# Expert bias term of the MoE loop moved from FP32 one-hot matmuls to a single float32r matmul over a high/low split bias table, with its staging, signalling and arena layout

A Trainium2 kernel in raw Bass, reviewed for correctness before it was run.

## The reference

~~~python
import math
import jax, jax.numpy as jnp
from jax import lax
import numpy as np
D_MODEL = 1024
BATCH = 1
SEQ = 256
DEPTH = 1
CHUNK = 64
Q_BLOCK = 128
POOL_WINDOWS = (2, 4, 8, 16)
N_POOL_GROUPS = len(POOL_WINDOWS)
POOL_WIDTH = D_MODEL // 2
POOL_GROUP = POOL_WIDTH // N_POOL_GROUPS
N_HEADS = 4
HEAD_DIM = D_MODEL // 16
V_HEAD_DIM = 2 * HEAD_DIM
QK_WIDTH = N_HEADS * 2 * HEAD_DIM
ATTN_WIDTH = N_HEADS * V_HEAD_DIM
ROT_DIM = HEAD_DIM // 4
ROPE_THETA = 500000.0
N_BRANCHES = 2
IN_WIDTH = POOL_WIDTH + 2 * QK_WIDTH + ATTN_WIDTH + N_BRANCHES * D_MODEL
N_EXPERTS = 32
TOP_K = 4
D_EXPERT = D_MODEL
SWIGLU_LIMIT = 7.0
SWIGLU_ALPHA = 1.702
NORM_EPS = 1e-6
kernel_name = "hybrid_pool_diffattn_moe_block"
def rmsnorm(x, g, eps=NORM_EPS):
    xf = x.astype(jnp.float32)
    y = xf * lax.rsqrt(jnp.mean(xf * xf, axis=-1, keepdims=True) + eps)
    return (y * g.astype(jnp.float32)).astype(x.dtype)
def rotary_tables(seq):
    inv_freq = ROPE_THETA ** (-jnp.arange(0, ROT_DIM, 2, dtype=jnp.float32) / ROT_DIM)
    ang = jnp.arange(seq, dtype=jnp.float32)[:, None] * inv_freq[None, :]
    return jnp.cos(ang), jnp.sin(ang)
def apply_partial_rotary(t, cos, sin):
    half = ROT_DIM // 2
    c = cos[None, :, None, None, :].astype(t.dtype)
    s = sin[None, :, None, None, :].astype(t.dtype)
    t1 = t[..., :half]
    t2 = t[..., half:ROT_DIM]
    return jnp.concatenate([t1 * c - t2 * s, t2 * c + t1 * s, t[..., ROT_DIM:]], axis=-1)
def multiscale_pool(u, w_grp, scale):
    b, s, _ = u.shape
    uf = u.astype(jnp.float32)
    count = jnp.arange(1, s + 1, dtype=jnp.float32)[None, :, None]
    outs = []
    for gi, w in enumerate(POOL_WINDOWS):
        ug = uf[..., gi * POOL_GROUP:(gi + 1) * POOL_GROUP]
        c = jnp.cumsum(ug, axis=1)
        c_lag = jnp.pad(c, ((0, 0), (w, 0), (0, 0)))[:, :s]
        mean = (c - c_lag) / jnp.minimum(count, float(w))
        outs.append(mean - ug)
    p = jnp.stack(outs, axis=2).astype(u.dtype)
    y = jnp.einsum('bsgc,gcd->bsgd', p, w_grp).reshape(b, s, POOL_WIDTH)
    return y * scale
def diff_attention(q, k, v, lam):
    s = q.shape[1]
    sm_scale = HEAD_DIM ** -0.5
    chunk_id = jnp.arange(s) // CHUNK
    outs = []
    for i in range(s // Q_BLOCK):
        lo, hi = i * Q_BLOCK, (i + 1) * Q_BLOCK
        qb = q[:, lo:hi]
        kb = k[:, :hi]
        vb = v[:, :hi]
        sc = jnp.einsum('bqhmd,bkhmd->bhmqk', qb, kb).astype(jnp.float32) * sm_scale
        mask = chunk_id[lo:hi, None] >= chunk_id[None, :hi]
        sc = jnp.where(mask[None, None, None], sc, -jnp.inf)
        p = jax.nn.softmax(sc, axis=-1)
        a = p[:, :, 0] - lam * p[:, :, 1]
        outs.append(jnp.einsum('bhqk,bkhd->bqhd', a.astype(v.dtype), vb))
    return jnp.concatenate(outs, axis=1)
def moe_ffn(h, router_w, router_b, w_gate, b_gate, w_up, b_up, w_down, b_down):
    b, s, d = h.shape
    t = h.reshape(-1, d)
    logits = (t @ router_w + router_b).astype(jnp.float32)
    top_v, top_i = lax.top_k(logits, TOP_K)
    top_p = jax.nn.softmax(top_v, axis=-1)
    comb = jnp.sum(jax.nn.one_hot(top_i, N_EXPERTS, dtype=jnp.float32) * top_p[..., None], axis=1)
    comb = comb.astype(h.dtype)
    out = jnp.zeros_like(t)
    for e in range(N_EXPERTS):
        g = jnp.minimum(t @ w_gate[e] + b_gate[e], SWIGLU_LIMIT)
        u = jnp.clip(t @ w_up[e] + b_up[e], -SWIGLU_LIMIT, SWIGLU_LIMIT)
        act = (u + 1.0) * (g * jax.nn.sigmoid(SWIGLU_ALPHA * g))
        out = out + comb[:, e:e + 1] * (act @ w_down[e] + b_down[e])
    return out.reshape(b, s, d)
def setup_inputs(seed: int = 0) -> dict:
    key = jax.random.key(seed)
    ks = jax.random.split(key, 26)
    f32 = jnp.float32
    nrm = lambda k, shape, sc: jax.random.normal(k, shape, f32) * sc
    L, D, E, F = DEPTH, D_MODEL, N_EXPERTS, D_EXPERT
    return {
        "x": nrm(ks[0], (BATCH, SEQ, D), 1.0),
        "mix_norm_g": 1.0 + nrm(ks[1], (L, D), 0.05),
        "w_in": nrm(ks[2], (L, D, IN_WIDTH), D ** -0.5),
        "b_branch_gate": nrm(ks[3], (L, N_BRANCHES * D), 0.02),
        "pool_w": nrm(ks[4], (L, N_POOL_GROUPS, POOL_GROUP, POOL_GROUP), POOL_GROUP ** -0.5),
        "pool_scale": 1.0 + nrm(ks[5], (L, POOL_WIDTH), 0.1),
        "pool_up": nrm(ks[6], (L, POOL_WIDTH, D), POOL_WIDTH ** -0.5),
        "q_norm_g": 1.0 + nrm(ks[7], (L, HEAD_DIM), 0.05),
        "k_norm_g": 1.0 + nrm(ks[8], (L, HEAD_DIM), 0.05),
        "lambda_q1": nrm(ks[9], (L, HEAD_DIM), 0.1),
        "lambda_k1": nrm(ks[10], (L, HEAD_DIM), 0.1),
        "lambda_q2": nrm(ks[11], (L, HEAD_DIM), 0.1),
        "lambda_k2": nrm(ks[12], (L, HEAD_DIM), 0.1),
        "subln_g": 1.0 + nrm(ks[13], (L, V_HEAD_DIM), 0.05),
        "attn_up": nrm(ks[14], (L, ATTN_WIDTH, D), ATTN_WIDTH ** -0.5),
        "w_out": nrm(ks[15], (L, D, D), D ** -0.5),
        "ffn_norm_g": 1.0 + nrm(ks[16], (L, D), 0.05),
        "router_w": nrm(ks[17], (L, D, E), D ** -0.5),
        "router_b": nrm(ks[18], (L, E), 0.01),
        "exp_w_gate": nrm(ks[19], (L, E, D, F), D ** -0.5),
        "exp_b_gate": nrm(ks[20], (L, E, F), 0.02),
        "exp_w_up": nrm(ks[21], (L, E, D, F), D ** -0.5),
        "exp_b_up": nrm(ks[22], (L, E, F), 0.02),
        "exp_w_down": nrm(ks[23], (L, E, F, D), F ** -0.5),
        "exp_b_down": nrm(ks[24], (L, E, D), 0.02),
    }
def reference(x, mix_norm_g, w_in, b_branch_gate, pool_w, pool_scale, pool_up, q_norm_g, k_norm_g,
              lambda_q1, lambda_k1, lambda_q2, lambda_k2, subln_g, attn_up, w_out, ffn_norm_g,
              router_w, router_b, exp_w_gate, exp_b_gate, exp_w_up, exp_b_up, exp_w_down, exp_b_down):
    b, s, d = x.shape
    cos, sin = rotary_tables(s)
    o_q = POOL_WIDTH
    o_k = o_q + QK_WIDTH
    o_v = o_k + QK_WIDTH
    o_g = o_v + ATTN_WIDTH
    for l in range(DEPTH):
        h = rmsnorm(x, mix_norm_g[l])
        proj = h @ w_in[l]
        u_pool = proj[..., :o_q]
        q = proj[..., o_q:o_k].reshape(b, s, N_HEADS, 2, HEAD_DIM)
        k = proj[..., o_k:o_v].reshape(b, s, N_HEADS, 2, HEAD_DIM)
        v = proj[..., o_v:o_g].reshape(b, s, N_HEADS, V_HEAD_DIM)
        gates = jax.nn.sigmoid(proj[..., o_g:] + b_branch_gate[l])
        g_pool, g_attn = gates[..., :d], gates[..., d:]
        y_pool = multiscale_pool(u_pool, pool_w[l], pool_scale[l]) @ pool_up[l]
        q = apply_partial_rotary(rmsnorm(q, q_norm_g[l]), cos, sin)
        k = apply_partial_rotary(rmsnorm(k, k_norm_g[l]), cos, sin)
        lam_init = 0.8 - 0.6 * math.exp(-0.3 * l)
        lam = (jnp.exp(jnp.sum(lambda_q1[l].astype(jnp.float32) * lambda_k1[l].astype(jnp.float32)))
               - jnp.exp(jnp.sum(lambda_q2[l].astype(jnp.float32) * lambda_k2[l].astype(jnp.float32)))
               + lam_init)
        o = diff_attention(q, k, v, lam)
        o = rmsnorm(o, subln_g[l]) * (1.0 - lam_init)
        y_attn = o.reshape(b, s, ATTN_WIDTH) @ attn_up[l]
        merged = g_pool * y_pool + g_attn * y_attn
        x = x + merged @ w_out[l]
        h2 = rmsnorm(x, ffn_norm_g[l])
        x = x + moe_ffn(h2, router_w[l], router_b[l], exp_w_gate[l], exp_b_gate[l],
                        exp_w_up[l], exp_b_up[l], exp_w_down[l], exp_b_down[l])
    return x
_drawn_inputs = setup_inputs
def setup_inputs(seed=0):
    import zlib
    import numpy as np
    out = dict(_drawn_inputs(seed))
    spreads = {}
    factors = {'b_branch_gate': 3.16,
     'lambda_k1': 5.419,
     'exp_b_gate': 7.054,
     'exp_b_up': 8.0,
     'exp_b_down': 6.691}
    for name, (base, spread) in spreads.items():
        noise = np.random.default_rng([zlib.crc32(name.encode()), seed]).standard_normal(out[name].shape)
        drawn = base * np.exp(spread * noise) if base else spread * noise
        out[name] = __import__('jax').numpy.asarray(drawn.astype(out[name].dtype))
    for name, factor in factors.items():
        out[name] = (out[name] * factor).astype(out[name].dtype)
    return out
~~~

## The kernel before

This version passed the check below.

Parts that the change does not touch are left out, as marked.

~~~python
from contextlib import ExitStack
import numpy as np
import concourse.bass as bass
from concourse import mybir
ALU = mybir.AluOpType
ACT = mybir.ActivationFunctionType
AX = mybir.AxisListType
F32 = mybir.dt.float32
F32R = mybir.dt.float32r
BF16 = mybir.dt.bfloat16
I32 = mybir.dt.int32
U32 = mybir.dt.uint32
P = 128
D = 1024
S = 256
NT = S // P
NC = D // P
HEADS, HD, VD = 4, 64, 128
QK = HEADS * 2 * HD
POOLW = 512
NG = 4
PAD = 16
CHUNK = 64
ROT = HD // 4
E = 32
TOPK = 4
F = 1024
EPS = 1e-6
LIMIT, ALPHA = 7.0, 1.702
LAM_INIT = 0.8 - 0.6
MASKED = -1e30
HALF = 512
SLOTS = 8
PIECE = NC * HALF
BLOCK = 64
ROUNDS = S // BLOCK
UNROLL = 4
STEPS = E // UNROLL
PIECES_PER_EXPERT = 6
ARENA = 16400
C_IDENT, C_TRI, C_ONES, C_IOTA, C_INV, C_COS, C_SIN, C_WIDTH = 0, 128, 256, 384, 448, 512, 528, 544
R_MIXG, R_BGATE, R_PSCALE, R_SUBLN, R_FFNG, R_ROWS = 0, 8, 24, 28, 29, 37
# ... lines 43 to 56 left out
def build(nc, A, consts, out):
    with ExitStack() as ctx:
        def sb(name, shape, dt=F32):
            return ctx.enter_context(nc.sbuf_tensor(name, shape, dt))
        def sem(name):
            return ctx.enter_context(nc.semaphore(name))
        ps = ctx.enter_context(nc.psum_tensor("ps", [P, 8, HALF], F32))
        with ExitStack() as same_place:
            ring_r = [same_place.enter_context(nc.sbuf_tensor(f"ring_r{k}", [P, PIECE], F32R)) for k in range(SLOTS)]
# ... lines 66 to 72 left out
        with nc.sbuf_tensor("arena_r", [P, ARENA], F32R) as arena_r:
# ... lines 74 to 90 left out
        kT = part(HEADS * S).rearrange("p (h s) -> p h s", h=HEADS)
        places["gate"] = taken[0]
        gate = part(2 * NC * S).rearrange("p (c s) -> p c s", c=2 * NC)
        vtok = part(NT * 512).rearrange("p (t c) -> p t c", t=NT)
        places["u"] = taken[0]
        uT = part(NG * (S + PAD)).rearrange("p (g s) -> p g s", g=NG)
        places["p"] = taken[0]
        pT = part(NG * S).rearrange("p (g s) -> p g s", g=NG)
        sums = part(2 * (S + PAD)).rearrange("p (b s) -> p b s", b=2)
# ... lines 100 to 104 left out
        def pair(hi, lo, chunks):
            return tuple(arena_r[:, a:a + chunks * S].rearrange("p (c s) -> p c s", c=chunks) for a in (hi, lo))
        o_split = pair(places["q"], places["k"], HEADS)
        y_split = pair(places["u"], places["p"], NG)
        m_split = pair(places["gate"], places["gate"] + NC * S, NC)
        prow = otok_flat[:, 0:P]
        lamv = otok_flat[:, P:P + 4 * HD].rearrange("p (i d) -> p i d", i=4)
        squares = prob.rearrange("p b m s -> p b (m s)")
        junk = gate[:, NC:, :].rearrange("p (t c) s -> p t (c s)", t=NT)
        first_end = taken[0]
        gq = part(HD)
        gk = part(HD)
        poolw = part(NG * P).rearrange("p (g d) -> p g d", g=NG)
        rw = part(NC * E).rearrange("p (c e) -> p c e", c=NC)
        rb = part(E)
        h2 = hT.rearrange("p c s -> p (c s)").rearrange("p (t d) -> p t d", t=NT)
        taken[0] = NC * S
        x2T = part(NC * S).rearrange("p (c s) -> p c s", c=NC)
        h_in = part(2 * NC * BLOCK).rearrange("p (b c h s) -> p b c h s", b=2, c=4, h=2)
        h_got = part(HALF)
        g1 = part(HALF)
        sig = part(HALF)
        gs = part(HALF)
        u1 = part(HALF)
        act_out = part(HALF)
        actT = part(NC * BLOCK).rearrange("p (c h s) -> p c h s", c=4, h=2)
        y_e = part(HALF)
        pickT = part(S)
        pick = part(2 * NT * BLOCK).rearrange("p (b t s) -> p b t s", b=2, t=NT)
        pickw = part(2 * NT * 2 * BLOCK).rearrange("p (b t h s) -> p b t h s", b=2, t=NT, h=2)
        this_e = part(2 * 3 * BLOCK).rearrange("p (b k s) -> p b k s", b=2, k=3)
        bias_rows = part(D)
        rank_tab = part(NT * (ROUNDS + 1) * E).rearrange("p (t n) -> p t n", t=NT)
        comb_tab = part(NT * (ROUNDS + 1) * E).rearrange("p (t n) -> p t n", t=NT)
        places["eq4"] = taken[0]
        eq4 = part(NT * TOPK * E).rearrange("p (t k e) -> p t k e", t=NT, k=TOPK)
        eq4w = part(NT * TOPK * E).rearrange("p (t k e) -> p t k e", t=NT, k=TOPK)
        logit = part(NT * E).rearrange("p (t e) -> p t e", t=NT)
        chosen = part(NT * E).rearrange("p (t e) -> p t e", t=NT)
        combf = part(NT * E).rearrange("p (t e) -> p t e", t=NT)
        ranks = part(NT * E).rearrange("p (t e) -> p t e", t=NT)
        junk2 = (actT.rearrange("p c h s -> p (c h s)"),
                 arena[:, places["eq4"]:places["eq4"] + HALF])
        logitT = g1[:, 0:S]
        assert taken[0] <= first_end, (taken[0], first_end)
        top = sb("top", [P, NT, 8])
        topi = sb("topi", [P, NT, 8], U32)
        topf = sb("topf", [P, NT, 8])
        topw = sb("topw", [P, NT, TOPK])
        junk_o = sb("junk_o", [P, VD])
        scrap = sb("scrap", [P, 2])
        mask_q = sb("mask_q", [1, P], BF16)
        mask_k = sb("mask_k", [1, CHUNK], BF16)
        zrow = sb("zrow", [1, HALF], BF16)
        rounds_i = sb("rounds_i", [1, 1], I32)
        ss = small[:, 0:2]
        rstd = small[:, 2:4]
        qss = small[:, 8:40].rearrange("p (i g) -> p i g", i=4)
        qrs = small[:, 40:72].rearrange("p (i g) -> p i g", i=4)
        lam2 = small[:, 136:138]
# ... lines 165 to 176 left out
        ropeb = sb("ropeb", [P, 8, 16])
        params = ([(gq, A["q_norm_g"][0:1, :].broadcast_to([P, HD])), (gk, A["k_norm_g"][0:1, :].broadcast_to([P, HD]))]
                  + [(lamv[:, i, :], A[n][0:1, :].broadcast_to([P, HD]))
                     for i, n in enumerate(("lambda_q1", "lambda_q2", "lambda_k1", "lambda_k2"))]
                  + [(poolw, A["pool_w"][0].rearrange("g c d -> c g d")),
                     (rw, A["router_w"][0].rearrange("(c p) e -> p c e", p=P)),
                     (rb, A["router_b"][0:1, :].broadcast_to([P, E]))])
        rows = [(R_MIXG, A["mix_norm_g"].rearrange("l (c p) -> (l c) p", p=P)),
                (R_BGATE, A["b_branch_gate"].rearrange("l (c p) -> (l c) p", p=P)),
# ... lines 186 to 188 left out
        PARAMS = len(params)
# ... lines 190 to 262 left out
        rounds_ready = sem("rounds_ready")
        pick_ready = sem("pick_ready")
        first_pick = sem("first_pick")
        gathered = sem("gathered")
        h_in_ready = sem("h_in_ready")
        g_ready = sem("g_ready")
        sig_ready = sem("sig_ready")
        act_ready = sem("act_ready")
        pick_T = sem("pick_T")
        pickT_ready = sem("pickT_ready")
        expert_step = sem("expert_step")
        hg_ready = sem("hg_ready")
        h_turned = sem("h_turned")
        act_T = sem("act_T")
        actT_ready = sem("actT_ready")
        y_ready = sem("y_ready")
        rows_zero = sem("rows_zero")
        bias_in = sem("bias_in")
        scattered = sem("scattered")
        out_ready = sem("out_ready")
        block = ctx.enter_context(nc.Block())
        w_in = A["w_in"][0].rearrange("(c p) n -> p c n", p=P)
        w_out = A["w_out"][0].rearrange("(c p) n -> p c n", p=P)
        def whole(w):
            return w.rearrange("(c p) n -> p c n", p=P)
        def cut(w, half):
            return w[:, :, HALF * half:HALF * (half + 1)]
        front = ([w_in[:, :, 512 + 512 * i:1024 + 512 * i] for i in range(3)] + [w_in[:, :, 0:512]]
                 + [w_in[:, :, 2048 + 512 * i:2560 + 512 * i] for i in range(2)]
                 + [whole(A["pool_up"][0])]
                 + [w_in[:, :, 3072 + 512 * i:3584 + 512 * i] for i in range(2)]
                 + [whole(A["attn_up"][0])] + [cut(w_out, 0), cut(w_out, 1)])
        Q_P, K_P, V_P, U_P, GA_P, PUP_P, GB_P, AUP_P, WO_P = 0, 1, 2, 3, 4, 6, 7, 9, 10
        FRONT = len(front)
        LAND, HIS, H_SLOT = 4, 3, 7
        SPLIT = [K_P, V_P, U_P, GA_P, GA_P + 1, PUP_P, GB_P, GB_P + 1, AUP_P, WO_P, WO_P + 1]
        BY_GPSIMD = (GA_P, GA_P + 1, PUP_P, GB_P)
# ... lines 300 to 302 left out
        ORDER = [GB1 % LAND, H_SLOT, AUP_P % LAND, hi_slot(AUP_P), WO_P % LAND, hi_slot(WO_P), WO1 % LAND, hi_slot(WO1)]
        LEFT_BY = [GB1, GB1, AUP_P, AUP_P, WO_P, WO_P, WO1, WO1]
        assert sorted(ORDER) == list(range(SLOTS))
        BEFORE = [len([n for n in range(FRONT) if n % LAND == k]) for k in ORDER]
        def as_chunks(ap, wide):
            return ap.rearrange("p (c n) -> p c n", c=4 if wide else NC)
        def front_slot(n, wide=False):
            return as_chunks(ring[:, n % LAND, :], wide)
        def split_piece(n):
            return ring_r[hi_slot(n)][:], ring_r[n % LAND][:]
        def split_slot(n, wide=False):
            return tuple(as_chunks(ap, wide) for ap in split_piece(n))
        def slot(n):
# ... lines 316 to 318 left out
        PARTS = 4
# ... lines 320 to 326 left out
        STEPS_ATT = len(units) + 2
        LATE = 3
# ... lines 329 to 350 left out
        def _(sp):
# ... lines 352 to 355 left out
            for n, src in enumerate(front):
# ... lines 357 to 362 left out
                if n == GB_P + 1:
                    sp.wait_ge(qk_T, 4)
                    for t in range(NT):
                        sp.dma_start(xt[:, t, :], A["x"][0, P * t:P * (t + 1), :]).then_inc(x_again, 16)
            def expert_pieces(step, at, first=False):
                for j in range(UNROLL):
                    for m, name in enumerate(("exp_w_gate", "exp_w_up", "exp_w_down")):
# ... lines 370 to 395 left out
        def _(pe):
            mm, tr = nc.tensor.matmul, nc.tensor.transpose
            ALL = slice(None)
# ... lines 399 to 414 left out
            pe.wait_ge(rows_in, 16 * 5)
            tr(ps[:, 0, 0:R_ROWS], prow[0:R_ROWS, :], ident[0:R_ROWS, 0:R_ROWS]).then_inc(cols_T, 1)
            for t in range(NT):
                pe.wait_ge(h_ready, t + 1)
# ... lines 419 to 583 left out
            for b in range(4):
                mm(ps[:, b, :], zrow[:, 0:P], zrow[:], start=True, stop=True)
            pe.wait_ge(chosen_ready, 1)
            mm(ps[:, 5, 0:E], tri, chosen[:, 0, :], start=True, stop=True)
            mm(ps[:, 5, E:2 * E], ones, chosen[:, 0, :], start=True, stop=False)
            mm(ps[:, 5, E:2 * E], tri, chosen[:, 1, :], start=False, stop=True).then_inc(rank_done, 1)
            for t in range(NT):
                last = mm(ps[0:1, 7, 0:E], ones[:, 0:1], chosen[:, t, :], start=(t == 0), stop=(t == NT - 1))
            last.then_inc(rank_done, 1)
            def gather(buf):
                for t in range(NT):
                    for half in range(2):
                        last = mm(ps[BLOCK * half:BLOCK * (half + 1), 6, :], pick[:, buf, t, :],
                                  h2[:, t, HALF * half:HALF * (half + 1)], start=(t == 0), stop=(t == NT - 1))
                last.then_inc(gathered, 1)
            def turn(bank, src):
                for c in range(4):
                    last = tr(ps[:, bank, P * c:P * (c + 1)], src[:, P * c:P * (c + 1)], ident)
                return last
            def scatter(signal=None):
                for t in range(NT):
                    for half in range(2):
                        rows = slice(BLOCK * half, BLOCK * (half + 1))
                        last = mm(ps[:, 2 * t + half, :], pickT[rows, P * t:P * (t + 1)], y_e[rows, :],
                                  start=False, stop=True, skip_group_check=True)
                        if signal:
                            last.then_inc(signal, 1)
            pe.wait_ge(first_pick, 1)
            pe.wait_ge(h2_ready, 2 * NT)
            gather(0)
            pe.wait_ge(pick_ready, 1)
            pe.wait_ge(hg_ready, 1)
            turn(6, h_got).then_inc(h_turned, 1)
            pe.wait_ge(rows_zero, 1)
            pe.wait_ge(bias_in, 16 * 3)
            pe.wait_ge(rounds_ready, 1)
            rounds = pe.value_load(rounds_i[0:1, 0:1], min_val=1, max_val=ROUNDS)
            with pe.Fori(0, rounds) as r:
                with pe.Fori(0, STEPS) as step:
                    done = (r * STEPS + step) * UNROLL
                    landed = (r * STEPS + step) * (16 * UNROLL * PIECES_PER_EXPERT // SLOTS)
                    for j in range(UNROLL):
                        buf = j % 2
                        def product(k, bank, src):
                            n = PIECES_PER_EXPERT * j + k
                            pe.wait_ge(slot_in[ORDER[n % SLOTS]], landed + 16 * (BEFORE[n % SLOTS] + n // SLOTS + 1))
                            for c in range(4):
                                for half in range(2):
                                    last = mm(ps[BLOCK * half:BLOCK * (half + 1), bank, :], src[:, c, k % 2, :],
                                              slot(n)[:, c, HALF * half:HALF * (half + 1)],
                                              start=False, stop=(k % 2 == 1 and c == 3))
                            last.then_inc(piece_done, 1)
                        def biases(k, bank):
                            for half in range(2):
                                mm(ps[BLOCK * half:BLOCK * (half + 1), bank, :], this_e[:, buf, k, :],
                                   bias_rows[:, HALF * half:HALF * (half + 1)], start=True, stop=False)
                        biases(0, 4)
                        pe.wait_ge(h_in_ready, done + (j + 1))
                        product(0, 4, h_in[:, buf])
                        product(1, 4, h_in[:, buf])
                        pe.wait_ge(y_ready, done + (j + 1))
                        pe.wait_ge(pickT_ready, done + (j + 1))
                        scatter()
                        biases(1, 5)
                        product(2, 5, h_in[:, buf])
                        product(3, 5, h_in[:, buf])
                        pe.wait_ge(pick_ready, done + (j + 2))
                        gather(1 - buf)
                        pe.wait_ge(act_ready, done + (j + 1))
                        turn(7, act_out).then_inc(act_T, 1)
                        for t in range(NT):
                            last = tr(ps[:, 5, P * t:P * (t + 1)], pickw[:, buf, t].rearrange("p h s -> p (h s)"), ident)
                        last.then_inc(pick_T, 1)
                        pe.wait_ge(hg_ready, done + (j + 2))
# ... lines 658 to 661 left out
                        product(5, 7, actT)
            pe.wait_ge(pickT_ready, rounds * E + 1)
            pe.wait_ge(y_ready, rounds * E + 1)
            scatter(signal=scattered)
        @block.scalar
        def _(act):
            fn = nc.scalar.activation
            act.dma_start(con[:], consts).then_inc(con_in, 16)
            act.dma_start(gain[:], A["ffn_norm_g"].rearrange("l (h p c) -> p (l h) c", h=2, p=P)).then_inc(gain_in, 16)
            act.wait_ge(zero_col, 1)
# ... lines 672 to 678 left out
            def hi_part(n, q):
# ... lines 680 to 684 left out
                hi, _lo = split_piece(n)
                nc.scalar.copy(quarter(hi, q), quarter(ring[:, n % LAND, :], q)).then_inc(w_hi, 1)
            def hi_parts(n):
                for q in range(PARTS):
                    hi_part(n, q)
            for t in range(NT):
                for q in range(2):
                    act.wait_ge(hT_ready, 2 * t + q + 1)
                    place = (slice(None), slice(4 * q, 4 * q + 4), slice(P * t, P * (t + 1)))
                    nc.scalar.copy(h_split[0][place], hT[place]).then_inc(h_hi, 1)
            hi_parts(K_P)
            for i in range(4):
# ... lines 697 to 750 left out
            for step in range(STEPS_ATT):
# ... lines 752 to 762 left out
                if 1 <= step <= len(units):
                    t, h = units[step - 1]
                    act.wait_ge(diff_T, step)
                    nc.scalar.copy(diffT[:, (step - 1) % 2, 0:P * (t + 1)], ps[:, 2, 0:P * (t + 1)]).then_inc(diffT_ready, 1)
                if step >= 2:
                    t, h = units[step - 2]
# ... lines 769 to 787 left out
            for m in range(NC):
                act.wait_ge(merged, m + 1)
                nc.scalar.copy(m_split[0][:, m, :], gate[:, NC + m, :]).then_inc(m_hi, 1)
            def squares2(t, half):
                act.wait_ge(x2_ready, 2 * t + half + 1)
                fn(junk2[half], xt[:, t, HALF * half:HALF * (half + 1)], ACT.Square,
                   accum_out=ss2[:, t, half:half + 1]).then_inc(x2_sq, 1)
            def root2(t):
                act.wait_ge(x2_var, t + 1)
                fn(rstd[:, t:t + 1], rstd[:, t:t + 1], ACT.Sqrt).then_inc(x2_std, 1)
            def turned(t):
                act.wait_ge(x2_T, 2 * t + 2)
                nc.scalar.copy(x2T[:, 4:8, P * t:P * (t + 1)],
                               ps[:, 2 * t + 1, :].rearrange("p (c s) -> p c s", c=4)).then_inc(x2T_odd, 1)
            squares2(0, 0)
            for k, name in enumerate(("exp_b_gate", "exp_b_up", "exp_b_down")):
                act.dma_start(bias_rows[E * k:E * (k + 1), :], A[name][0]).then_inc(bias_in, 16)
            squares2(0, 1)
            root2(0)
            squares2(1, 0)
            turned(0)
            turned(1)
            squares2(1, 1)
            root2(1)
            act.wait_ge(logit_done, 1)
            nc.scalar.copy(logitT, ps[:, 4, 0:S]).then_inc(logitT_ready, 1)
            act.wait_ge(top_ready, 1)
            fn(topw[:], topw[:], ACT.Exp).then_inc(top_exp, 1)
            act.wait_ge(gathered, 1)
            nc.scalar.copy(h_got, ps[:, 6, :]).then_inc(hg_ready, 1)
            act.wait_ge(rounds_ready, 1)
            rounds = act.value_load(rounds_i[0:1, 0:1], min_val=1, max_val=ROUNDS)
            with act.Fori(0, rounds) as r:
                with act.Fori(0, STEPS) as step:
                    done = (r * STEPS + step) * UNROLL
                    for j in range(UNROLL):
                        act.wait_ge(g_ready, done + (j + 1))
                        fn(sig, g1, ACT.Sigmoid, scale=ALPHA).then_inc(sig_ready, 1)
                        act.wait_ge(gathered, done + (j + 2))
                        nc.scalar.copy(h_got, ps[:, 6, :]).then_inc(hg_ready, 1)
                        act.wait_ge(act_T, done + (j + 1))
                        nc.scalar.copy(actT.rearrange("p c h s -> p (c h s)"), ps[:, 7, :]).then_inc(actT_ready, 1)
                        act.wait_ge(pick_T, done + (j + 1))
                        nc.scalar.copy(pickT, ps[:, 5, 0:S]).then_inc(pickT_ready, 1)
                        act.wait_ge(piece_done, done * PIECES_PER_EXPERT + (PIECES_PER_EXPERT * j + 6))
                        nc.scalar.copy(y_e, ps[:, 7, :]).then_inc(y_ready, 1)
        @block.gpsimd
        def _(pool):
            steps = [0]
            def own(ins):
                steps[0] += 1
                ins.then_inc(pool_step, 1)
                pool.wait_ge(pool_step, steps[0])
            gp = nc.gpsimd
            own(gp.memset(uT[:, :, 0:PAD], 0.0))
            gp.memset(mask_q[:, 0:CHUNK], 1.0).then_inc(mask_ready, 1)
            gp.memset(mask_q[:, CHUNK:], 0.0).then_inc(mask_ready, 1)
            gp.memset(mask_k[:], MASKED).then_inc(mask_ready, 1)
            pool.wait_ge(mask_ready, 3)
            gp.memset(zrow[:], 0.0).then_inc(zero_row, 1)
            pool.wait_ge(zero_row, 1)
            pool.wait_ge(con_in, 16)
            def lo_parts(n):
                hi, lo = split_piece(n)
                for q in range(PARTS):
                    pool.wait_ge(w_hi, PARTS * SPLIT.index(n) + q + 1)
                    gp.tensor_tensor(quarter(lo, q), quarter(ring[:, n % LAND, :], q), quarter(hi, q).bitcast(F32),
                                     ALU.subtract).then_inc(w_lo_pool, 1)
            lo_parts(BY_GPSIMD[0])
            for g in range(NG):
                if g == NG // 2:
                    lo_parts(BY_GPSIMD[1])
                strip_read(pool, ("u", g))
                cur = uT[:, g, :]
                for k in range(g + 1):
                    lo, shift = (2 << k) - 1, 1 << k
                    nxt = sums[:, k % 2, :]
                    own(gp.tensor_tensor(nxt[:, lo:], cur[:, lo:], cur[:, lo - shift:S + PAD - shift], ALU.add))
                    cur = nxt
                gp.tensor_scalar(pT[:, g, 16:], cur[:, PAD + 16:], 1.0 / (2 << g), None, ALU.mult)
                own(gp.tensor_tensor(pT[:, g, 0:16], cur[:, PAD:PAD + 16], con[:, C_INV + 16 * g:C_INV + 16 * g + 16],
                                     ALU.mult))
                gp.tensor_tensor(pT[:, g, :], pT[:, g, :], uT[:, g, PAD:], ALU.subtract).then_inc(pooled, 1)
            for n in BY_GPSIMD[2:]:
                lo_parts(n)
            for m in range(NC):
                pool.wait_ge(m_hi, m + 1)
                gp.tensor_tensor(m_split[1][:, m, :], gate[:, NC + m, :], m_split[0][:, m, :].bitcast(F32),
                                 ALU.subtract).then_inc(m_lo, 1)
            pool.wait_ge(wo_done, 1)
            gp.memset(y_e, 0.0).then_inc(y_ready, 1)
            pool.wait_ge(y_ready, 1)
            gp.memset(pickT, 0.0).then_inc(pickT_ready, 1)
            pool.wait_ge(pickT_ready, 1)
            gp.memset(bias_rows[3 * E:, :], 0.0).then_inc(rows_zero, 1)
        @block.vector
        def _(dve):
            v = nc.vector
            steps = [0]
            def own(ins):
                steps[0] += 1
                ins.then_inc(dve_step, 1)
                dve.wait_ge(dve_step, steps[0])
            def wide(col, shape, axis):
                return col.unsqueeze(axis).broadcast_to(shape)
            v.memset(scrap[:, 0:1], 1.0).then_inc(zero_col, 1)
            for t in range(NT):
                dve.wait_ge(x_sq, t + 1)
                v.tensor_scalar(rstd[:, t:t + 1], ss[:, t:t + 1], 1.0 / D, EPS, ALU.mult, ALU.add).then_inc(x_var, 1)
            for t in range(NT):
                dve.wait_ge(x_std, t + 1)
# ... lines 899 to 912 left out
            def minus(dst, whole_ap, hi):
                return v.tensor_tensor(dst, whole_ap, hi.bitcast(F32), ALU.subtract)
            def lo_part(n, q):
                dve.wait_ge(w_hi, PARTS * SPLIT.index(n) + q + 1)
# ... lines 917 to 928 left out
            own(v.tensor_tensor(lamv[:, 0:2, :], lamv[:, 0:2, :], lamv[:, 2:4, :], ALU.mult))
            v.tensor_reduce(lam2, lamv[:, 0:2, :], AX.X, ALU.add).then_inc(lam_sum, 1)
            for i in range(4):
                w, t = divmod(i, NT)
# ... lines 933 to 935 left out
                own(v.tensor_reduce(qss[:, i, :], squares[:, i % 2, :].rearrange("p (g d) -> p g d", d=HD), AX.X, ALU.add))
                v.tensor_scalar(qrs[:, i, :], qss[:, i, :], 1.0 / HD, EPS, ALU.mult, ALU.add).then_inc(qk_var, 1)
                dve.wait_ge(qk_std, i + 1)
                own(v.reciprocal(qrs[:, i, :], qrs[:, i, :]))
# ... lines 940 to 948 left out
                own(v.tensor_tensor(z[:, :, 0:8], z[:, :, 0:8], ropeb[:, :, 0:8], ALU.subtract))
                v.tensor_tensor(z[:, :, 8:16], z[:, :, 8:16], ropeb[:, :, 8:16], ALU.add).then_inc(qk_ready, 1)
            lo_parts(U_P)
            for t in range(NT):
# ... lines 953 to 962 left out
            for step in range(len(units)):
# ... lines 964 to 974 left out
                v.scalar_tensor_tensor(out=diff[:, b, 0:keys], in0=prob[:, b, 0, 0:keys], scalar=den[:, b, 0:1],
                                       in1=prob[:, b, 1, 0:keys], op0=ALU.mult, op1=ALU.add).then_inc(diff_ready, 1)
            for i in range(2):
                s = ("group", i)
# ... lines 979 to 985 left out
            dve.wait_ge(o_ready, len(units))
            v.tensor_scalar(ors, oss, 1.0 / VD, EPS, ALU.mult, ALU.add).then_inc(o_var, 1)
            def head_norms():
                dve.wait_ge(o_std, 1)
# ... lines 990 to 1004 left out
            for t in range(NT):
                dve.wait_ge(o_hi, t + 1)
                part_t = (slice(None), slice(None), slice(P * t, P * (t + 1)))
                v.scalar_tensor_tensor(out=o_split[1][part_t], in0=ps[:, 2 + t, :].rearrange("p (h s) -> p h s", h=HEADS),
                                       scalar=subln8, in1=o_split[0][part_t].bitcast(F32), op0=ALU.mult,
                                       op1=ALU.subtract).then_inc(o_lo, 1)
            lo_parts(WO_P)
            for m in range(NC):
# ... lines 1013 to 1016 left out
                strip_read(dve, s)
                v.tensor_tensor(gate[:, NC + m, :], gate[:, m, :], gate[:, NC + m, :], ALU.add).then_inc(merged, 1)
            lo_parts(WO_P + 1)
            dve.wait_ge(x_again, 16 * NT)
            def residual(t, half):
                dve.wait_ge(wo_done, 2 * t + half + 1)
                z = xt[:, t, HALF * half:HALF * (half + 1)]
                v.tensor_tensor(z, z, ps[:, 4 + 2 * t + half, :], ALU.add).then_inc(x2_ready, 1)
            def normed(t):
                dve.wait_ge(x2_sq, 2 * t + 2)
                own(v.tensor_tensor(ss[:, t:t + 1], ss2[:, t, 0:1], ss2[:, t, 1:2], ALU.add))
                v.tensor_scalar(rstd[:, t:t + 1], ss[:, t:t + 1], 1.0 / D, EPS, ALU.mult, ALU.add).then_inc(x2_var, 1)
                dve.wait_ge(x2_std, t + 1)
                own(v.reciprocal(rstd[:, t:t + 1], rstd[:, t:t + 1]))
                for half in range(2):
                    part_cols = slice(HALF * half, HALF * (half + 1))
                    v.tensor_scalar(h2[:, t, part_cols].rearrange("q (c p) -> q p c", c=4),
                                    xt[:, t, part_cols].rearrange("q (p c) -> q p c", c=4), rstd[:, t:t + 1], None,
                                    ALU.mult).then_inc(h2_ready, 1)
            def turned(t):
                dve.wait_ge(x2_T, 2 * t + 1)
                v.tensor_copy(x2T[:, 0:4, P * t:P * (t + 1)],
                              ps[:, 2 * t, :].rearrange("p (c s) -> p c s", c=4)).then_inc(x2T_even, 1)
            residual(0, 0)
            residual(0, 1)
            normed(0)
            v.tensor_tensor(rw, rw, wide(cols[:, R_FFNG:R_FFNG + NC], [P, NC, E], 2), ALU.mult).then_inc(rw_ready, 1)
            residual(1, 0)
            turned(0)
            residual(1, 1)
            turned(1)
            normed(1)
            dve.wait_ge(logit_T, 1)
            own(v.tensor_reduce(logit, ps[:, 6:8, 0:P].rearrange("p t (g e) -> p t e g", g=4), AX.X, ALU.add))
            for t in range(NT):
                last = v.scalar_tensor_tensor(out=logit[:, t, :], in0=logit[:, t, :], scalar=rstd[:, t:t + 1], in1=rb,
                                              op0=ALU.mult, op1=ALU.add)
            own(last)
            for t in range(NT):
                last = v.max(top[:, t, :], logit[:, t, :])
            own(last)
            v.tensor_tensor(topw[:], top[:, :, 0:TOPK], top[:, :, 0:1].broadcast_to([P, NT, TOPK]),
                            ALU.subtract).then_inc(top_ready, 1)
            for t in range(NT):
                last = v.max_index(topi[:, t, :], top[:, t, :], logit[:, t, :])
# ... lines 1062 to 1066 left out
            own(last)
            v.tensor_reduce(chosen, eq4.rearrange("p t k e -> p t e k"), AX.X, ALU.add).then_inc(chosen_ready, 1)
            dve.wait_ge(top_exp, 1)
            own(v.tensor_reduce(psum4, topw[:], AX.X, ALU.add))
            own(v.reciprocal(psum4, psum4))
            own(v.tensor_tensor(topw[:], topw[:], wide(psum4, [P, NT, TOPK], 2), ALU.mult))
            dve.wait_ge(rank_done, 1)
            own(v.tensor_tensor(ranks, ps[:, 5, 0:2 * E].rearrange("p (t e) -> p t e", t=NT), chosen, ALU.mult))
            def rank_block(r):
                return v.tensor_scalar(rank_tab[:, :, E * r:E * (r + 1)], ranks, -1.0 - BLOCK * r, None, ALU.add)
            own(rank_block(0))
            def select(n, buf):
                for t in range(NT):
                    last = v.tensor_scalar(pick[:, buf, t, :], iota, rank_tab[:, t, bass.ds(n, 1)], None, ALU.is_equal)
                return last
            def weigh(n, buf):
                for t in range(NT):
                    v.tensor_scalar(pickw[:, buf, t], wide(iota, [P, 2, BLOCK], 1), rank_tab[:, t, bass.ds(n, 1)],
                                    comb_tab[:, t, bass.ds(n, 1)], ALU.is_equal, ALU.mult)
            def name_expert(e, buf):
                for k in range(3):
                    last = v.tensor_copy(this_e[:, buf, k, :],
                                         con[:, bass.ds(e + (C_IDENT + E * k), 1)].broadcast_to([P, BLOCK]))
                last.then_inc(pick_ready, 1)
            select(0, 0).then_inc(first_pick, 1)
            name_expert(0, 0)
            for r in range(1, ROUNDS + 1):
                last = rank_block(r)
            own(last)
            dve.wait_ge(rank_done, 2)
            own(v.tensor_reduce(cnt, ps[0:1, 7, 0:E], AX.X, ALU.max))
            own(v.tensor_scalar(cnt2[:, 0:1], cnt, float(BLOCK), 1.0, ALU.is_gt, ALU.add))
            own(v.scalar_tensor_tensor(out=cnt2[:, 1:2], in0=cnt, scalar=2.0 * BLOCK, in1=cnt2[:, 0:1],
                                       op0=ALU.is_gt, op1=ALU.add))
            v.scalar_tensor_tensor(out=rounds_i[:], in0=cnt, scalar=3.0 * BLOCK, in1=cnt2[:, 1:2],
                                   op0=ALU.is_gt, op1=ALU.add).then_inc(rounds_ready, 1)
            for t in range(NT):
                last = v.tensor_tensor(eq4w[:, t], eq4[:, t], wide(topw[:, t, :], [P, TOPK, E], 2), ALU.mult)
            own(last)
            own(v.tensor_reduce(combf, eq4w.rearrange("p t k e -> p t e k"), AX.X, ALU.add))
            own(v.tensor_copy(comb_tab.rearrange("p t (r e) -> p t r e", e=E),
                          combf.unsqueeze(2).broadcast_to([P, NT, ROUNDS + 1, E])))
            weigh(0, 0)
            def gathered_in(buf):
                v.tensor_tensor(h_in[:, buf], ps[:, 6, :].rearrange("p (c h s) -> p c h s", c=4, h=2),
                                wide(gain[:].rearrange("p h c -> p c h"), [P, 4, 2, BLOCK], 3),
                                ALU.mult).then_inc(h_in_ready, 1)
            dve.wait_ge(gain_in, 16)
# ... lines 1115 to 1118 left out
            with dve.Fori(0, rounds) as r:
                with dve.Fori(0, STEPS) as step:
                    done = (r * STEPS + step) * UNROLL
                    after = ((step + 1) & (STEPS - 1)) * UNROLL
                    for j in range(UNROLL):
# ... lines 1124 to 1129 left out
                        dve.wait_ge(sig_ready, done + (j + 1))
                        v.tensor_tensor(gs, g1, sig, ALU.mult).then_inc(expert_step, 1)
                        dve.wait_ge(piece_done, done * PIECES_PER_EXPERT + (PIECES_PER_EXPERT * j + 4))
                        v.tensor_scalar(u1, ps[:, 5, :], LIMIT, -LIMIT, ALU.min, ALU.max).then_inc(expert_step, 1)
# ... lines 1134 to 1140 left out
            for t in range(NT):
                for half in range(2):
                    dve.wait_ge(scattered, 2 * t + half + 1)
                    z = xt[:, t, HALF * half:HALF * (half + 1)]
                    v.tensor_tensor(z, z, ps[:, 2 * t + half, :], ALU.add).then_inc(out_ready, 1)
_INS = ["x", "mix_norm_g", "w_in", "b_branch_gate", "pool_w", "pool_scale", "pool_up", "q_norm_g", "k_norm_g",
        "lambda_q1", "lambda_k1", "lambda_q2", "lambda_k2", "subln_g", "attn_up", "w_out", "ffn_norm_g",
        "router_w", "router_b", "exp_w_gate", "exp_b_gate", "exp_w_up", "exp_b_up", "exp_w_down", "exp_b_down"]
def kernel(**inputs):
# ... lines 1150 to 1153 left out
    for name in _INS:
        a = np.ascontiguousarray(inputs[name])
        arrays["in_" + name] = a
        aps[name] = nc.dram_tensor("in_" + name, a.shape, mybir.dt.from_np(a.dtype), kind="ExternalInput").ap()
    arrays["shape_constants"] = shape_constants()
    consts = nc.dram_tensor("shape_constants", (P, C_WIDTH), F32, kind="ExternalInput").ap()
    out = nc.dram_tensor("out", (1, S, D), F32, kind="ExternalOutput").ap()
# ... lines 1161 to 1164 left out
~~~

## The change

The expert biases used to be added by two FP32 matmuls per product, one per column half. The change stores each bias as a float32r high part and a float32r remainder on separate 32-row groups, for both column halves, so that one full-width float32r matmul seeds all 128 PSUM rows of a bank. The raw biases land by DMA in a staging area over `sig`, `gs` and `u1`. ScalarE then rounds them to float32r and GpSimd forms the remainders. A small table `of_expert` gives the one-hot columns, so naming the next expert takes one VectorE copy instead of three.

~~~diff
--- before.py
+++ after.py
@@ -122,8 +122,9 @@
         x2T = part(NC * S).rearrange("p (c s) -> p c s", c=NC)
         h_in = part(2 * NC * BLOCK).rearrange("p (b c h s) -> p b c h s", b=2, c=4, h=2)
         h_got = part(HALF)
         g1 = part(HALF)
+        places["sig"] = taken[0]
         sig = part(HALF)
         gs = part(HALF)
         u1 = part(HALF)
         act_out = part(HALF)
@@ -131,10 +132,15 @@
         y_e = part(HALF)
         pickT = part(S)
         pick = part(2 * NT * BLOCK).rearrange("p (b t s) -> p b t s", b=2, t=NT)
         pickw = part(2 * NT * 2 * BLOCK).rearrange("p (b t h s) -> p b t h s", b=2, t=NT, h=2)
-        this_e = part(2 * 3 * BLOCK).rearrange("p (b k s) -> p b k s", b=2, k=3)
-        bias_rows = part(D)
+        places["expert"] = taken[0]
+        part(2 * P)
+        this_e = arena_r[:, places["expert"]:places["expert"] + 2 * P].rearrange("p (b h s) -> p b h s", b=2, h=2)
+        places["bias"] = taken[0]
+        part(3 * HALF)
+        bias_rows = arena_r[:, places["bias"]:places["bias"] + 3 * HALF].rearrange("p (k n) -> p k n", k=3)
+        of_expert = part(2 * E).rearrange("p (h e) -> p h e", h=2)
         rank_tab = part(NT * (ROUNDS + 1) * E).rearrange("p (t n) -> p t n", t=NT)
         comb_tab = part(NT * (ROUNDS + 1) * E).rearrange("p (t n) -> p t n", t=NT)
         places["eq4"] = taken[0]
         eq4 = part(NT * TOPK * E).rearrange("p (t k e) -> p t k e", t=NT, k=TOPK)
@@ -145,8 +151,9 @@
         ranks = part(NT * E).rearrange("p (t e) -> p t e", t=NT)
         junk2 = (actT.rearrange("p c h s -> p (c h s)"),
                  arena[:, places["eq4"]:places["eq4"] + HALF])
         logitT = g1[:, 0:S]
+        bias_raw = arena[:, places["sig"]:places["sig"] + 3 * HALF].rearrange("p (k n) -> p k n", k=3)
         assert taken[0] <= first_end, (taken[0], first_end)
         top = sb("top", [P, NT, 8])
         topi = sb("topi", [P, NT, 8], U32)
         topf = sb("topf", [P, NT, 8])
@@ -275,10 +282,11 @@
         h_turned = sem("h_turned")
         act_T = sem("act_T")
         actT_ready = sem("actT_ready")
         y_ready = sem("y_ready")
-        rows_zero = sem("rows_zero")
         bias_in = sem("bias_in")
+        bias_hi = sem("bias_hi")
+        bias_lo = sem("bias_lo")
         scattered = sem("scattered")
         out_ready = sem("out_ready")
         block = ctx.enter_context(nc.Block())
         w_in = A["w_in"][0].rearrange("(c p) n -> p c n", p=P)
@@ -613,10 +621,10 @@
             gather(0)
             pe.wait_ge(pick_ready, 1)
             pe.wait_ge(hg_ready, 1)
             turn(6, h_got).then_inc(h_turned, 1)
-            pe.wait_ge(rows_zero, 1)
-            pe.wait_ge(bias_in, 16 * 3)
+            pe.wait_ge(bias_hi, 1)
+            pe.wait_ge(bias_lo, 2)
             pe.wait_ge(rounds_ready, 1)
             rounds = pe.value_load(rounds_i[0:1, 0:1], min_val=1, max_val=ROUNDS)
             with pe.Fori(0, rounds) as r:
                 with pe.Fori(0, STEPS) as step:
@@ -630,14 +638,13 @@
                             for c in range(4):
                                 for half in range(2):
                                     last = mm(ps[BLOCK * half:BLOCK * (half + 1), bank, :], src[:, c, k % 2, :],
                                               slot(n)[:, c, HALF * half:HALF * (half + 1)],
-                                              start=False, stop=(k % 2 == 1 and c == 3))
+                                              start=False, stop=(k % 2 == 1 and c == 3), skip_group_check=True)
                             last.then_inc(piece_done, 1)
                         def biases(k, bank):
-                            for half in range(2):
-                                mm(ps[BLOCK * half:BLOCK * (half + 1), bank, :], this_e[:, buf, k, :],
-                                   bias_rows[:, HALF * half:HALF * (half + 1)], start=True, stop=False)
+                            mm(ps[:, bank, :], this_e[:, buf].rearrange("p h s -> p (h s)"), bias_rows[:, k, :],
+                               start=True, stop=False, skip_group_check=True)
                         biases(0, 4)
                         pe.wait_ge(h_in_ready, done + (j + 1))
                         product(0, 4, h_in[:, buf])
                         product(1, 4, h_in[:, buf])
@@ -800,16 +807,21 @@
                 nc.scalar.copy(x2T[:, 4:8, P * t:P * (t + 1)],
                                ps[:, 2 * t + 1, :].rearrange("p (c s) -> p c s", c=4)).then_inc(x2T_odd, 1)
             squares2(0, 0)
             for k, name in enumerate(("exp_b_gate", "exp_b_up", "exp_b_down")):
-                act.dma_start(bias_rows[E * k:E * (k + 1), :], A[name][0]).then_inc(bias_in, 16)
+                for row in range(4):
+                    half = row // 2
+                    act.dma_start(bias_raw[E * row:E * (row + 1), k, :],
+                                  A[name][0][:, HALF * half:HALF * (half + 1)]).then_inc(bias_in, 16)
             squares2(0, 1)
             root2(0)
             squares2(1, 0)
             turned(0)
             turned(1)
             squares2(1, 1)
             root2(1)
+            act.wait_ge(bias_in, 16 * 12)
+            nc.scalar.copy(bias_rows, bias_raw).then_inc(bias_hi, 1)
             act.wait_ge(logit_done, 1)
             nc.scalar.copy(logitT, ps[:, 4, 0:S]).then_inc(logitT_ready, 1)
             act.wait_ge(top_ready, 1)
             fn(topw[:], topw[:], ACT.Exp).then_inc(top_exp, 1)
@@ -877,10 +889,13 @@
             pool.wait_ge(wo_done, 1)
             gp.memset(y_e, 0.0).then_inc(y_ready, 1)
             pool.wait_ge(y_ready, 1)
             gp.memset(pickT, 0.0).then_inc(pickT_ready, 1)
-            pool.wait_ge(pickT_ready, 1)
-            gp.memset(bias_rows[3 * E:, :], 0.0).then_inc(rows_zero, 1)
+            pool.wait_ge(bias_hi, 1)
+            for half in range(2):
+                low = slice(BLOCK * half + E, BLOCK * (half + 1))
+                gp.tensor_tensor(bias_rows[low], bias_raw[low], bias_rows[low].bitcast(F32),
+                                 ALU.subtract).then_inc(bias_lo, 1)
         @block.vector
         def _(dve):
             v = nc.vector
             steps = [0]
@@ -1039,8 +1054,10 @@
                               ps[:, 2 * t, :].rearrange("p (c s) -> p c s", c=4)).then_inc(x2T_even, 1)
             residual(0, 0)
             residual(0, 1)
             normed(0)
+            by_row = ident.rearrange("p (h q e) -> p h q e", h=2, q=2)
+            own(v.tensor_tensor(of_expert, by_row[:, :, 0, :], by_row[:, :, 1, :], ALU.add))
             v.tensor_tensor(rw, rw, wide(cols[:, R_FFNG:R_FFNG + NC], [P, NC, E], 2), ALU.mult).then_inc(rw_ready, 1)
             residual(1, 0)
             turned(0)
             residual(1, 1)
@@ -1083,12 +1100,9 @@
                 for t in range(NT):
                     v.tensor_scalar(pickw[:, buf, t], wide(iota, [P, 2, BLOCK], 1), rank_tab[:, t, bass.ds(n, 1)],
                                     comb_tab[:, t, bass.ds(n, 1)], ALU.is_equal, ALU.mult)
             def name_expert(e, buf):
-                for k in range(3):
-                    last = v.tensor_copy(this_e[:, buf, k, :],
-                                         con[:, bass.ds(e + (C_IDENT + E * k), 1)].broadcast_to([P, BLOCK]))
-                last.then_inc(pick_ready, 1)
+                v.tensor_copy(this_e[:, buf], of_expert[:, :, bass.ds(e, 1)].broadcast_to([P, 2, BLOCK])).then_inc(pick_ready, 1)
             select(0, 0).then_inc(first_pick, 1)
             name_expert(0, 0)
             for r in range(1, ROUNDS + 1):
                 last = rank_block(r)
~~~

## The check

The check is the build for the chip, then a run in the instruction-level simulator with its race detector on. The run must end, and the outputs must be finite and agree with the reference within bounds. The ways it can end:

A. it passes
B. a data race: two accesses to the same memory (SBUF, PSUM or DRAM) that nothing orders, a PSUM bank conflict among them
C. a semaphore race: a wait that different increments can meet, or an increment or clear that is not ordered with a wait and can change what the wait sees
D. deadlock or hang: instructions wait on each other for ever, whether the build finds the cycle, the simulator stops, or the run times out
E. NaN or inf turns up in an output or on the way
F. wrong values: finite, but they differ from the reference by more than the check allows
G. a read of memory that was never written or still holds another tile's data, or an access out of bounds
H. the build refuses the kernel: no space, an operand or instruction that the hardware rules do not allow, or a check of the builder such as low-precision accumulation
I. the chip stops the program with an error

## The review, before the run

**Layout.** The reset `taken[0] = NC * S` gives these second-phase columns: `x2T` 2048–4096, `h_in` 4096–5120, `h_got` 5120, `g1` 5632, `sig` 6144, `gs` 6656, `u1` 7168, `act_out` 7680–8192, `actT` 8192. After the change `this_e` is at 10240, `bias_rows` at 10496–12032 and `of_expert` at 12032. The total is 13504, which should fit under `first_end`.

In the first phase `hT` takes 0–2048, and `qT` and `kT` take 1024 each. `gate` is then 4096–8192. The allocations before `kT` are partly hidden. `H_SLOT` suggests the split of h lives in the ring, and the known parts leave no room for another 2048 columns ahead of `gate`.

**Staging buffer `bias_raw` (least trusted).** It covers 6144–7680. `m_split = pair(places["gate"], places["gate"] + NC * S, NC)` puts the low half of the merged activations at 6144–8192, 256 columns per chunk. The twelve DMAs therefore overwrite chunks 0 to 5 of `m_split[1]`, which is a w_out matmul operand.

The DMAs follow only `squares2(0, 0)`, which waits for `x2_ready` 1. VectorE gives that after `dve.wait_ge(wo_done, 2 * t + half + 1)` with value 1. So one of four w_out output blocks is known to be finished. The order (0,0), (0,1), (1,0), (1,1) in `residual`, with `normed(0)` before `residual(1, 0)`, says that PE is still working on the others. The t=1 blocks read columns 128–255 of every chunk of `m_split[1]`. Nothing orders those reads before the DMA writes.

The earlier code avoided this area at that moment. `junk2` uses `actT` (8192 on) and `eq4`; `y_e`, `pickT` and the old `bias_rows` also lie past 8192. Everything from `h_in` to `act_out` was first written after all of w_out. A wait for `wo_done` 4 before the DMAs would close this.

The race vanishes only if the hidden PE code runs chunks outermost over all four banks, or finishes every low-part product before the first `wo_done`. The staged completions argue against both.

**After staging.** The wait `act.wait_ge(bias_in, 16 * 12)` matches 3 × 4 DMAs of 16. The ScalarE copy precedes `bias_hi`, GpSimd waits on it, and PE waits for `bias_lo` 2, which is two increments. Loop writes of `sig`, `gs` and `u1` follow PE products that are behind that wait, so the late reuse is safe. No cycle of waits appears.

**Indices.** `of_expert[p,h,e]` is 1 at p = 64h+e and p = 64h+32+e. DMA rows 0 and 1 hold half 0; rows 2 and 3 hold half 1. The subtracted slices are partitions 32–63 and 96–127. The product is high plus low of the right column half on rows 64h to 64h+63. This is correct.

**PSUM.** One `start=True` matmul covers 128 partitions × 512 columns and sets the written bits. The half-partition products then accumulate. This agrees with the Trainium skill's "PSUM — Partial Sum Buffer", where the first matmul clears the bank over the quadrants it writes. `skip_group_check=True` covers the mixed group shapes.

**`this_e` and `pick_ready`.** There is still one increment per call. Both buffers are kept, and the PE waits on them are unchanged.

**Build and dtypes.** Writing float32r through `arena_r` and subtracting with `.bitcast(F32)` follow patterns already used for `m_split`. The [128,128] × [128,512] shape is legal.

**Numerics.** The one-hot is exactly 1, and high plus remainder loses almost nothing.

**Uninitialised reads.** The four row groups fill all 128 partitions, so dropping the old memset is sound.

Chances: A 0.10, B 0.80, C 0.01, D 0.01, E 0.01, F 0.03, G 0.01, H 0.03, I 0.00.

Forecast: B

## The result

The version failed with a data race.

~~~text
RaceCondition: Single-core race (core 0)
WRITE(arena) without proper synchronization with prior op READ(arena_r) which is PE instruction #911, but this WRITE is only synchronized with PE instructions through #909. The current op is SDMA packets on HWDGE queue of Activation (qActDynamicHW) engines 0,1,2,3,4,5,6,7,8,9,10,11,12,13,14,15 (#2 on engine 0).
Prior Instruction I-1574 :  PE Matmult out=[dt.float32@ps_set+2560:[[4096, 128], [1, 512]]] in=[dt.float32r@ring_r5_set:[[4096, 128], [1, 512]], dt.float32r@arena_r_set+6144:[[16400, 128], [1, 128]]] start_tensor_calc=False stop_tensor_calc=False tile_size=(128, 128) tile_position=(0, 0) 
Current Instruction I-2355 : ACT DMACopy out=[dt.float32@arena_set+6144:[[16400, 32], [1, 512]]] in=[dt.float32@in_exp_b_gate_set:[[1024, 32], [1, 512]]] queue=qActDynamicHW mode=Copy oob_is_err=True cce_op=AluOpType.bypass single_packet=False ant_dge_precooked=True  update:S[bias_in]+=16
~~~

## The repair

A later version passed the same check. Against the failing version:

~~~diff
--- before.py
+++ after.py
@@ -117,19 +117,18 @@
         poolw = part(NG * P).rearrange("p (g d) -> p g d", g=NG)
         rw = part(NC * E).rearrange("p (c e) -> p c e", c=NC)
         rb = part(E)
         h2 = hT.rearrange("p c s -> p (c s)").rearrange("p (t d) -> p t d", t=NT)
         taken[0] = NC * S
         x2T = part(NC * S).rearrange("p (c s) -> p c s", c=NC)
         h_in = part(2 * NC * BLOCK).rearrange("p (b c h s) -> p b c h s", b=2, c=4, h=2)
         h_got = part(HALF)
         g1 = part(HALF)
-        places["sig"] = taken[0]
         sig = part(HALF)
         gs = part(HALF)
         u1 = part(HALF)
         act_out = part(HALF)
         actT = part(NC * BLOCK).rearrange("p (c h s) -> p c h s", c=4, h=2)
         y_e = part(HALF)
         pickT = part(S)
         pick = part(2 * NT * BLOCK).rearrange("p (b t s) -> p b t s", b=2, t=NT)
         pickw = part(2 * NT * 2 * BLOCK).rearrange("p (b t h s) -> p b t h s", b=2, t=NT, h=2)
@@ -146,19 +145,19 @@
         eq4 = part(NT * TOPK * E).rearrange("p (t k e) -> p t k e", t=NT, k=TOPK)
         eq4w = part(NT * TOPK * E).rearrange("p (t k e) -> p t k e", t=NT, k=TOPK)
         logit = part(NT * E).rearrange("p (t e) -> p t e", t=NT)
         chosen = part(NT * E).rearrange("p (t e) -> p t e", t=NT)
         combf = part(NT * E).rearrange("p (t e) -> p t e", t=NT)
         ranks = part(NT * E).rearrange("p (t e) -> p t e", t=NT)
         junk2 = (actT.rearrange("p c h s -> p (c h s)"),
                  arena[:, places["eq4"]:places["eq4"] + HALF])
         logitT = g1[:, 0:S]
-        bias_raw = arena[:, places["sig"]:places["sig"] + 3 * HALF].rearrange("p (k n) -> p k n", k=3)
+        bias_raw = arena[:, taken[0]:taken[0] + 3 * HALF].rearrange("p (k n) -> p k n", k=3)
         assert taken[0] <= first_end, (taken[0], first_end)
         top = sb("top", [P, NT, 8])
         topi = sb("topi", [P, NT, 8], U32)
         topf = sb("topf", [P, NT, 8])
         topw = sb("topw", [P, NT, TOPK])
         junk_o = sb("junk_o", [P, VD])
         scrap = sb("scrap", [P, 2])
         mask_q = sb("mask_q", [1, P], BF16)
         mask_k = sb("mask_k", [1, CHUNK], BF16)
@@ -884,23 +883,25 @@
                 lo_parts(n)
             for m in range(NC):
                 pool.wait_ge(m_hi, m + 1)
                 gp.tensor_tensor(m_split[1][:, m, :], gate[:, NC + m, :], m_split[0][:, m, :].bitcast(F32),
                                  ALU.subtract).then_inc(m_lo, 1)
             pool.wait_ge(wo_done, 1)
             gp.memset(y_e, 0.0).then_inc(y_ready, 1)
             pool.wait_ge(y_ready, 1)
             gp.memset(pickT, 0.0).then_inc(pickT_ready, 1)
+            pool.wait_ge(pickT_ready, 1)
             pool.wait_ge(bias_hi, 1)
             for half in range(2):
                 low = slice(BLOCK * half + E, BLOCK * (half + 1))
                 gp.tensor_tensor(bias_rows[low], bias_raw[low], bias_rows[low].bitcast(F32),
                                  ALU.subtract).then_inc(bias_lo, 1)
+                pool.wait_ge(bias_lo, half + 1)
         @block.vector
         def _(dve):
             v = nc.vector
             steps = [0]
             def own(ins):
                 steps[0] += 1
                 ins.then_inc(dve_step, 1)
                 dve.wait_ge(dve_step, steps[0])
             def wide(col, shape, axis):
~~~

## Which parts matter

Each of these was run through the same check:

- only the part of the repair at lines 155 to 155 (from `bias_raw = arena[:, places["sig"]:places["sig"] + 3 * HALF].rearrange(`) of the failing version: failed with a data race ("RaceCondition: Serialization hazard (Pool instruction with Q7 core 2 writing SBUF partitions 32-47 then Pool instruction with Q7 core 0 writing SBUF partitions 32-47): the earlier instruction is Pool instruction #58 and engine Pool is only synchronized with Pool instructions through #57 when the current instruction issues; two Q7 cores both reading, or both writing, the same 16 SBUF partitions at the same time can corrupt data and hang the Pool engine (seen on trn2 hardware). Make the Pool engine wait for the earlier instruction's completion before it is")
- only the part of the repair at lines 893 to 893 (from `pool.wait_ge(bias_hi, 1)`) of the failing version: failed with a data race, as before
- only the part of the repair at lines 898 to 898 (from `@block.vector`) of the failing version: failed with a data race, as before
- the repair without its part at lines 126 to 126 (from `places["sig"] = taken[0]`) of the failing version: passed the check
- the repair without its part at lines 893 to 893 (from `pool.wait_ge(bias_hi, 1)`) of the failing version: failed with a data race ("RaceCondition: Serialization hazard (Pool instruction with Q7 core 2 writing SBUF partitions 32-47 then Pool instruction with Q7 core 0 writing SBUF partitions 32-47): the earlier instruction is Pool instruction #58 and engine Pool is only synchronized with Pool instructions through #57 when the current instruction issues; two Q7 cores both reading, or both writing, the same 16 SBUF partitions at the same time can corrupt data and hang the Pool engine (seen on trn2 hardware). Make the Pool engine wait for the earlier instruction's completion before it is")
- the repair without its part at lines 898 to 898 (from `@block.vector`) of the failing version: passed the check

## Why

The first fault is the place chosen for the staging buffer: `bias_raw = arena[:, places["sig"]:places["sig"] + 3 * HALF]`. Counting the parts from `taken[0] = NC * S` puts `sig` at column 6144, so `bias_raw` spans 6144 to 7680. `m_split = pair(places["gate"], places["gate"] + NC * S, NC)` puts the low half of the merged activations at `gate` + 2048. The tool message shows a PE read of `arena_r_set+6144` and a DMA write of `arena_set+6144`, which fits `gate` at 4096. At 256 columns per chunk, the staging covers chunks 0 to 5 of `m_split[1]`.

The bias DMAs stand after `squares2(0, 0)`, which waits for `x2_ready` 1. VectorE gives that increment from `residual(0, 0)`, after `wo_done` 1. `residual` waits for `wo_done` values up to 4, one per output block, so three blocks may still be running.

The reported matmul writes `ps_set+2560`. That is 2560 / 512 = bank 5, and by `4 + 2 * t + half` it is t=0, half=1. It reads columns 6144 to 6271, the first 128 tokens of chunk 0 of `m_split[1]`. The DMA's 32 partitions of 512 columns from 6144, with `exp_b_gate` read from its start, are the copy for `row` 0, k=0. The DMA is ordered behind PE #909, and the read is #911.

The second fault was hidden behind the first. The change deleted `pool.wait_ge(pickT_ready, 1)`, which stood after `gp.memset(pickT, 0.0)` in the passing version. The memset covers all 128 partitions. The next GpSimd instruction writes `bias_rows[low]` from partition 32. According to the tool, core 2 writes partitions 32-47 for the earlier instruction and core 0 for the later one. The two touch different columns, but the hazard is counted per 16 partitions. `pool.wait_ge(bias_hi, 1)` waits for ScalarE, and nothing shown makes that follow the memset.

**The repair.** Line 155 moves `bias_raw` to `taken[0]`, which counts to 13504 and so spans 13504 to 15040. It no longer shares bytes with `m_split[1]`, so this cures the first race. Alone it fails with the Pool hazard.

The restored `pool.wait_ge(pickT_ready, 1)` cures the second fault by making the memset complete first. Alone it fails "as before". The repair without it fails with the Pool hazard. Neither part is enough alone.

The other two parts do not matter to the check. The repair passed without the removal of `places["sig"] = taken[0]`, which only drops an unused name. It also passed without `pool.wait_ge(bias_lo, half + 1)`. Its two subtractions write partitions 32-63 and 96-127, which do not overlap. Leaving out both parts together was not run.

**What is not settled.** A wait for `wo_done` 4 before the DMAs, in the old place, was not run; it would still need the restored Pool wait. What the first phase keeps in columns 13504 to 15040 cannot be worked out from the lines printed. The assert compares only `taken[0]` with `first_end` and does not count the extra 1536 columns, so the passing run is what supports the new place.

## On a chip

Both faults could do harm on a chip: the DMA could replace w_out operands with raw biases before TensorE reads them, giving wrong values with no error, though whether the timing would hit is not shown. That rests on the code and on the Trainium skill's "Trainium Architecture — The Big Picture", which calls unsynchronised concurrent access to the same memory a real hazard. For the Pool pair, the tool message says such overlap can corrupt data and hang the Pool engine, "seen on trn2 hardware".

## The review in hindsight

The forecast of B was right, and the named place is the one the tool reported. The deciding step was laying out the arena with numbers. `bias_raw` at 6144–7680 was set against the low half of `m_split`, and then the wait was counted: "one of four w_out output blocks is known to be finished".

The reading was slightly too narrow in naming only the t=1 blocks. The reported read belongs to t=0, half=1, bank 5. The bank formula in `residual` identifies that block, and its wait value `2 * t + half + 1` is 2 there, so `wo_done` 1 does not cover it.

One real miss: the review never weighed the deleted `pool.wait_ge(pickT_ready, 1)`. Under "After staging" it accepted that GpSimd waits on `bias_hi`, without asking what now orders `gp.memset(pickT, 0.0)` before the subtractions at partitions 32 and 96. The diff shows that wait removed between two Pool instructions. The offered cure, "A wait for `wo_done` 4 before the DMAs would close this", addresses the first race only; the runs of parts show that a second one remains.

## What to carry to other kernels

When a change lays a new buffer over an old region, compute the columns of every view of that region, aliases of another dtype included. Then check that the writer waits for the last reader and not merely for the first of several completions.
When a wait between two GpSimd instructions is removed, check the partitions each one reads and writes: a run above failed on two instructions over one 16-partition group although their columns differ. After finding one race, keep reading: the failing version's run reported only the first of two faults here.
